# A change to a kernel

A Trainium2 kernel in raw Bass. Each change is traced through the code before it is run; then its result is given, and at the end why.

## The inputs

From the reference program:

~~~python
D_MODEL = 1024
BATCH = 1
SEQ = 1024
DEPTH = 1
HG_HEADS = 4
HG_DK = 128
HG_DV = 128
HG_WIDTH = HG_HEADS * HG_DK
HG_CHUNK = 64
DA_HEADS = 4
DA_HEAD = 64
DA_VDIM = 2 * DA_HEAD
DA_QK_WIDTH = DA_HEADS * 2 * DA_HEAD
DA_WIDTH = DA_HEADS * DA_VDIM
Q_BLOCK = 128
ROPE_THETA = 10000.0
N_GROUPS = 4
EXPERTS_PER_GROUP = 8
N_EXPERTS = N_GROUPS * EXPERTS_PER_GROUP
TOP_K = 2
D_FF_EXPERT = 512
MOE_BLOCK = 128
EPS = 1e-6
IN_COLS = 4 * HG_WIDTH + 2 * DA_QK_WIDTH + DA_WIDTH + 2 * D_MODEL
HEAD_DIM = 64
MIX_WIDTH = D_MODEL
A_HEADS = (MIX_WIDTH // 2) // HEAD_DIM
A_KV_HEADS = 2
A_GROUP = A_HEADS // A_KV_HEADS
B_HEADS = (MIX_WIDTH // 2) // HEAD_DIM
WINDOW = 128
BLOCK = 128
D_FF = 4 * D_MODEL
A_Q_W = A_HEADS * HEAD_DIM
A_KV_W = A_KV_HEADS * HEAD_DIM
B_W = B_HEADS * HEAD_DIM
IN_SPLITS = tuple(np.cumsum([A_Q_W, A_KV_W, A_KV_W, B_W, B_W, B_W]).tolist())
IN_WIDTH = A_Q_W + 2 * A_KV_W + 3 * B_W + B_HEADS
_drawn_inputs = setup_inputs
def setup_inputs(seed=0):
    out = dict(first_inputs(seed))
    for name, value in second_inputs(seed + 1).items():
        if name != "x":
            out[name + "_2"] = value
    return out
def setup_inputs(seed=0):
    import zlib
    import numpy as np
    out = dict(_drawn_inputs(seed))
    spreads = {}
    factors = {'hg_out_norm': 3.116,
     'b_router_group': 3.491,
     'attn_norm_g_2': 5.658,
     'q_norm_a_2': 8.0,
     'k_norm_a_2': 8.0,
     'sink_logits_2': 193.978,
     'q_norm_b_2': 8.0,
     'k_norm_b_2': 8.0,
     'mlp_norm_g_2': 3.506}
    for name, (base, spread) in spreads.items():
        noise = np.random.default_rng([zlib.crc32(name.encode()), seed]).standard_normal(out[name].shape)
        drawn = base * np.exp(spread * noise) if base else spread * noise
        out[name] = __import__('jax').numpy.asarray(drawn.astype(out[name].dtype))
    for name, factor in factors.items():
        out[name] = (out[name] * factor).astype(out[name].dtype)
    return out
~~~

## The kernel

This version passes the check below. Parts that the changes do not touch are left out, as marked.

~~~python
from contextlib import ExitStack
import math
import numpy as np
import concourse.bass as bass
import concourse.mybir as mybir
from concourse.alu_op_type import AluOpType as ALU
ACT = mybir.ActivationFunctionType
AX = mybir.AxisListType
F32, F32R, BF16, I32 = mybir.dt.float32, mybir.dt.float32r, mybir.dt.bfloat16, mybir.dt.int32
P = 128
S, D = 1024, 1024
NT, ND = S // P, D // P
# ... lines 13 to 15 left out
HG_H, HG_D, CHUNK = 4, 128, 64
NCH = S // CHUNK
DA_H, DA_D = 4, 64
# ... lines 19 to 21 left out
TOPK = 2
NBLK = (S * TOPK + NE * (P - 1)) // P
# ... lines 24 to 26 left out
HD, AH, AKV, BH = 64, 8, 2, 8
# ... lines 28 to 31 left out
def chain(eng, sem):
    n = [0]
    def done(ins):
        n[0] += 1
        ins.then_inc(sem, 1)
        return n[0]
    def then(ins):
        eng.wait_ge(sem, done(ins))
# ... lines 40 to 53 left out
class Env:
    def __init__(self, nc, ctx, dram):
# ... lines 56 to 59 left out
        self.pair = [ctx.enter_context(nc.psum_tensor(f"banks{i}", [P, 2 * N], F32)) for i in range(4)]
        self.bank = [self.pair[i // 2][:, i % 2 * N:i % 2 * N + N] for i in range(8)]
# ... lines 62 to 67 left out
        self.xres = at("xres", XRES, [P, NT, D])
        self.ident = at("ident", CONST, [P, P])
# ... lines 70 to 73 left out
    def sem(self, name):
        self.nsem += 1
        self.sems.append(self.nc.alloc_semaphore(name=f"{name}_{self.nsem}"))
        return self.sems[-1]
    def recycle_sems(self):
        self.nc.clear_and_free_semaphores([s for s in self.sems if s not in self.kept_sems])
        self.nc.all_engine_barrier()
        self.sems, self.kept_sems = self.kept_sems, []
class Prelude:
# ... lines 83 to 90 stand in the diff
        self.raw = [at(f"first_raw{i}", kb, [P, ND // 2, N]) for i, kb in enumerate(raw_kb)]
        self.hi, self.lo = at("first_hi", hi_kb, [P, ND, N], F32R), at("first_lo", lo_kb, [P, ND, N], F32R)
# ... lines 93 to 99 stand in the diff
        self.link = sem(link_name)
    def raw_of(self, k):
        return self.raw[k // 4][:, k % 4, :]
    def load_half(self, eng, i):
        src = self.w[4 * i * P:4 * (i + 1) * P, self.cols:self.cols + N].rearrange("(k p) c -> p k c", p=P)
# ... lines 105 to 119 stand in the diff
        return x[:, 4 * h:4 * h + 4, t * P:(t + 1) * P]
    def turned_part(self, t, h):
        return self.v.bank[self.bank(t, h)].rearrange("p (c t) -> p c t", c=4)
    def act_high(self, act, t):
        for h in range(2):
            act.wait_ge(self.turned, 2 * t + h + 1)
            act.activation(self.part(self.v.act_hi, t, h), self.turned_part(t, h), ACT.Copy).then_inc(self.act_hi_done, 1)
    def act_low(self, dve, t):
        for h in range(2):
            dve.wait_ge(self.act_hi_done, 2 * t + h + 1)
            dve.tensor_tensor(self.part(self.v.act_lo, t, h), self.turned_part(t, h), self.part(self.v.act_hi, t, h).bitcast(F32),
                              ALU.subtract).then_inc(self.act_lo_done, 1)
    def root(self, act, t):
# ... lines 133 to 150 stand in the diff
            if t >= 2:
                pe.wait_ge(self.act_lo_done, 2 * (t - 2) + h + 1)
            for c in range(4):
                k = 4 * h + c
                mm = pe.transpose(self.v.bank[self.bank(t, h)][:, c * P:(c + 1) * P], self.xs(t)[:, k * P:(k + 1) * P], self.v.ident[:, :])
            mm.then_inc(self.turned, 1)
    def multiply(self, pe, t):
        rows_ = slice(t * P, (t + 1) * P)
        hi, lo, out = self.v.act_hi, self.v.act_lo, self.v.bank[t % 2][:, :]
        pe.wait_ge(self.act_lo_done, 2 * t + 2)
        if t >= 2:
# ... lines 162 to 172 stand in the diff
        self.turn(pe, 0)
# ... lines 174 to 179 stand in the diff
        self.junk = v.mem.at("junk", FREE + 64, [P, D])
    def xs(self, t):
        return self.v.xres[:, t, :]
    def sync(self, sp):
# ... lines 184 to 191 stand in the diff
            rows_(t)
    def square(self, act, t):
        act.wait_ge(self.rows_in[t], 16)
        if t:
# ... lines 196 to 247 stand in the diff
            act.wait_ge(self.squared, t)
        if t >= self.XS:
# ... lines 250 to 296 stand in the diff
        self.first, self.last, self.b0 = first, last, b0
        self.after = None
        self.units = NT if kind == "nat" else 2 * (cols // P)
class Ring:
    def __init__(self, v):
        self.v = v
        self.landed = [v.sem(f"w_landed{i}") for i in range(RING)]
        self.hi_done, self.lo_done = v.sem("w_hi_done"), v.sem("w_lo_done")
# ... lines 305 to 308 left out
    def high_first(self, act):
        for i in range(RING):
            act.wait_ge(self.landed[i], 16)
            act.activation(self.v.w_hi[:, i, :], self.v.w_raw[:, i, :], ACT.Copy).then_inc(self.hi_done, 1)
    def low_first(self, pool):
        for i in range(RING):
            pool.wait_ge(self.hi_done, i + 1)
            pool.tensor_tensor(self.v.w_lo[:, i, :], self.v.w_raw[:, i, :], self.v.w_hi[:, i, :].bitcast(F32), ALU.subtract).then_inc(self.lo_done, 1)
# ... lines 317 to 319 left out
class LastColumns:
    XS = 4
    def __init__(self, v, w, gain, act, raw_kb, hi_kb, lo_kb, gain_kb, junk_kb, xs_kb, start, free, freed):
        at, sem = v.mem.at, v.sem
        self.v, self.w, self.gain, self.act, self.start, self.free, self.freed = v, w, gain, act, start, free, freed
        self.raw = at("last_raw", raw_kb, [P, ND, N])
        self.hi, self.lo = at("last_hi", hi_kb, [P, ND, N], F32R), at("last_lo", lo_kb, [P, ND, N], F32R)
        self.gain_b, self.junk = at("gain_b", gain_kb, [P, D]), at("junk", junk_kb, [P, D])
        self.xs = at("xs", xs_kb, [P, self.XS, D])
        small = CONST + 5.5
        self.ss, self.ms, self.rt, self.r, self.tmp = (at(f"last_r{i}", small + 0.0625 * i, [P, NT]) for i in range(5))
        self.landed, self.gain_in = [sem(f"last_landed{i}") for i in range(2)], sem("gain_in")
        self.hi_done, self.lo_done = sem("last_hi_done"), sem("last_lo_done")
        self.out_done, self.added, self.squared = sem("last_out"), sem("last_added"), sem("last_squared")
        self.ms_done, self.rt_done, self.xs_done, self.turned = sem("ms_done"), sem("rt_done"), sem("xs_done"), sem("turned")
    def load(self, sp):
# ... lines 336 to 340 left out
        sp.dma_start(self.gain_b[:, :], self.gain.broadcast_to([P, D])).then_inc(self.gain_in, 16)
    def high(self, act):
        for k in range(ND):
            act.wait_ge(self.landed[k // 4], 16)
            act.activation(self.hi[:, k, :], self.raw[:, k, :], ACT.Copy).then_inc(self.hi_done, 1)
    def low(self, pool):
        for k in range(ND):
            pool.wait_ge(self.hi_done, k + 1)
            pool.tensor_tensor(self.lo[:, k, :], self.raw[:, k, :], self.hi[:, k, :].bitcast(F32), ALU.subtract).then_inc(self.lo_done, 1)
    def multiply(self, pe, t):
        hi, lo = self.act
# ... lines 352 to 368 left out
    def square(self, act, t):
        act.wait_ge(self.added, t + 1)
        if t:
            act.wait_ge(self.squared, t)
        act.activation(self.junk[:, :], self.v.xres[:, t, :], ACT.Square, accum_out=self.ss[:, t:t + 1]).then_inc(self.squared, 1)
        act.wait_ge(self.ms_done, t + 1)
        act.activation(self.rt[:, t:t + 1], self.ms[:, t:t + 1], ACT.Sqrt).then_inc(self.rt_done, 1)
    def norm(self, dve, then, t):
        if t == 0:
            dve.wait_ge(self.gain_in, 16)
        c = slice(t, t + 1)
        dve.wait_ge(self.squared, t + 1)
        dve.tensor_scalar(self.ms[:, c], self.ss[:, c], 1.0 / D, EPS, ALU.mult, ALU.add).then_inc(self.ms_done, 1)
        dve.wait_ge(self.rt_done, t + 1)
        inverse_root(dve, then, self.r[:, c], self.ms[:, c], self.rt[:, c], self.tmp[:, c])
        if t >= self.XS:
            dve.wait_ge(self.turned, 2 * (t - self.XS + 1))
        dve.scalar_tensor_tensor(out=self.xs[:, t % self.XS, :], in0=self.v.xres[:, t, :], scalar=self.r[:, c], in1=self.gain_b[:, :],
                                 op0=ALU.mult, op1=ALU.mult).then_inc(self.xs_done, 1)
# ... lines 388 to 401 left out
def dense_stage(v, tiles, dve_program, act_steps=None, act_after=None, sp_before=None, sp_steps=None, sems=None, prelude=None, tail=None, ring=None, head=None):
    nc, sem = v.nc, v.sem
    started = RING if ring else 0
    ring = ring or Ring(v)
    landed, hi_done, lo_done, used = ring.landed, ring.hi_done, ring.lo_done, sem("w_used")
    ready, free = sems
    act_steps, sp_steps = act_steps or {}, sp_steps or {}
    turns = [(tile, range(tile.units), n) for n, tile in enumerate(tiles)]
    with nc.Block() as block:
# ... lines 411 to 440 left out
        def _(act):
            def high(act, i):
                cols = turns[i][0].cols
                act.wait_ge(landed[i % RING], arrived[i])
                if i >= RING:
                    act.wait_ge(*spent[i - RING])
                act.activation(v.w_hi[:, i % RING, :cols], v.w_raw[:, i % RING, :cols], ACT.Copy).then_inc(hi_done, 1)
# ... lines 448 to 461 left out
        def _(pool):
            def low(pool, i):
                cols = turns[i][0].cols
                pool.wait_ge(hi_done, i + 1)
                pool.tensor_tensor(v.w_lo[:, i % RING, :cols], v.w_raw[:, i % RING, :cols],
                                   v.w_hi[:, i % RING, :cols].bitcast(F32), ALU.subtract).then_inc(lo_done, 1)
# ... lines 468 to 483 left out
        def _(pe):
# ... lines 485 to 494 left out
            for i, (tile, units, n) in enumerate(turns):
# ... lines 496 to 498 left out
                hi, lo = tile.act
# ... lines 500 to 528 left out
class Heads:
    def __init__(self, v, name, dst, heads, at_kb):
        at, sem = v.mem.at, v.sem
# ... lines 532 to 534 left out
        self.rt = at(name + "_rt", at_kb + 2.25, [P, NT, heads])
# ... lines 536 to 538 left out
    def take(self, dve, then, bank, t, free):
        x = self.dst(t)
        src = bank.rearrange("p (h d) -> p h d", h=self.h)
        dve.tensor_copy(x, src).then_inc(free, 1)
# ... lines 543 to 549 left out
    def root(self, act):
        act.wait_ge(self.ms_done, 1)
        act.activation(self.rt[:, :, :], self.ss[:, :, :], ACT.Sqrt).then_inc(self.rt_done, 1)
# ... lines 553 to 555 left out
    def scale(self, dve, then, t, gain):
# ... lines 557 to 587 left out
class GateColumns:
    def __init__(self, v):
        at, sem = v.mem.at, v.sem
# ... lines 591 to 593 left out
        self.hi = [at(f"gate_hi{i}", RINGS + 8 + 4 * i, [P, ND, P], F32R) for i in range(2)]
        self.lo = [at(f"gate_lo{i}", RINGS + 16 + 4 * i, [P, ND, P], F32R) for i in range(2)]
        self.staged = at("gate_staged", CONST + 2, [P, 2, N])
        self.landed = [sem(f"gate_w_landed{i}") for i in range(2)]
        self.hi_done, self.lo_done = sem("gate_hi_done"), sem("gate_lo_done")
        self.ready, self.read = sem("gate_ready"), sem("gate_read")
        self.stored = [sem(f"gate_stored{i}") for i in range(2)]
        self.drop_to = 2 * HG_BLOCKS + 12
    def raw_of(self, b):
        return (self.raw[b % 2] if b else self.raw_first)[:, :, :]
# ... lines 604 to 615 left out
    def high(self, act, b):
        act.wait_ge(self.landed[b % 2], 16 * (b // 2 + 1))
        if b >= 2:
            act.wait_ge(self.ready, 2 * (b - 1))
        act.activation(self.hi[b % 2][:, :, :], self.raw_of(b), ACT.Copy).then_inc(self.hi_done, 1)
    def low(self, pool, b):
        pool.wait_ge(self.hi_done, b + 1)
        pool.tensor_tensor(self.lo[b % 2][:, :, :], self.raw_of(b), self.hi[b % 2][:, :, :].bitcast(F32), ALU.subtract).then_inc(self.lo_done, 1)
# ... lines 624 to 651 left out
def project1_stage(v):
    nc, at, sem, d = v.nc, v.mem.at, v.sem, v.d
# ... lines 654 to 664 left out
    SLOTS = 2
# ... lines 666 to 668 left out
    ready, free = sem("bank_ready"), sem("bank_free")
# ... lines 670 to 693 left out
    def rows_of(x):
# ... lines 695 to 718 left out
    def dve_program(dve):
        done, then = chain(dve, link)
        def copy(name, dst):
            for b in range(8):
                n = 8 * index[name] + b + 1
                dve.wait_ge(ready, n)
                dve.tensor_copy(dst(b), v.bank[b][:, :]).then_inc(free, 1)
        MEANWHILE = 4
        def norm(name, heads, gain, before, meanwhile=None):
            n = 8 * index[name]
            for t in range(NT) if n else ():
                dve.wait_ge(ready, n + t + 1)
                heads.take(dve, then, v.bank[t][:, :], t, free)
            dve.wait_ge(free, n + NT)
            for t in range(NT):
                heads.stat(dve, then, t)
            heads.mean(dve)
            heads.inverse(dve, then)
            for t in range(NT):
                heads.scale(dve, then, t, gains[:, gain, :])
                rotate(dve, done, then, heads.dst(t), cos[:, t, :], sin[:, t, :], rot, turned_in)
                dve.wait_ge(turned_in, before + t + 1)
                if meanwhile and t == MEANWHILE:
                    meanwhile()
# ... lines 743 to 750 left out
    dense_stage(v, tiles, dve_program, steps, act_after, sp_before=load_tables, sp_steps={len(tiles) - 1: [first_gate_weights]}, sems=(ready, free),
                head=FirstOfInput(v, ready, free, keep_dq))
def hgrn_stage(v):
    nc, at, sem, d = v.nc, v.mem.at, v.sem, v.d
# ... lines 755 to 768 left out
    ssum, root, inv, itmp = (at(f"o_{n}", small + 0.75 + 0.125 * i, [P, HG_H, NT]) for i, n in enumerate(("ssum", "root", "inv", "tmp")))
# ... lines 770 to 777 left out
    v.hg_kept, v.rows_in = sem("hg_kept"), sem("qk_rows_in")
# ... lines 779 to 781 left out
    def head(x, h):
# ... lines 783 to 787 left out
    with nc.Block() as block:
# ... lines 789 to 892 left out
        def _(dve):
            done, then = chain(dve, link)
# ... lines 895 to 933 left out
            def states(h, half):
                dve.wait_ge(u_done, 2 * h + half + 1)
                for c in range(8 * half, 8 * half + 8):
                    u = own_sum(c)
                    if c == 0:
                        if h:
                            dve.wait_ge(o_done, 2 * h)
                        ins = dve.tensor_copy(st[:, 0, :], u)
                    else:
                        dve.wait_ge(state_done, NCH * h + c)
                        ins = dve.scalar_tensor_tensor(out=st[:, c, :], in0=st[:, c - 1, :], scalar=dec[:, h % 2, c:c + 1], in1=u,
# ... lines 945 to 999 left out
        def _(pe):
            v.gate_matmuls = gates.matmuls(pe)
            done = [0]
# ... lines 1003 to 1062 left out
def diff_attention_stage(v):
    nc, at, sem, d = v.nc, v.mem.at, v.sem, v.d
# ... lines 1065 to 1077 left out
    ssum, root, itmp = (at(f"oda_{i}", small + 0.625 + 0.125 * i, [P, NT, DA_H]) for i in range(3))
# ... lines 1079 to 1089 left out
    weighed, weigh_read, squared = sem("weighed"), sem("weigh_read"), sem("squared")
# ... lines 1091 to 1108 left out
    with nc.Block() as block:
# ... lines 1110 to 1135 left out
        def _(act):
# ... lines 1137 to 1152 left out
            def out(p):
# ... lines 1154 to 1160 left out
                x, scale = out_of(p), inv[:, p % 4, 0:1]
# ... lines 1162 to 1210 left out
        def _(dve):
            done, then = chain(dve, link)
# ... lines 1213 to 1265 left out
        def _(pe):
# ... lines 1267 to 1305 left out
            def weigh(p):
                i, h = units[p]
                free_banks(p)
                if p:
                    pe.wait_ge(weigh_read, p)
                if h == 0:
                    pe.wait_ge(dv_in[i], 16)
                for j in range(i + 1):
                    mm = pe.matmul(out_of(p), aT[:, p % 2, j * P:(j + 1) * P], dv[:, j, h * P:(h + 1) * P],
                                   start=(j == 0), stop=(j == i))
                mm.then_inc(weighed, 1)
# ... lines 1317 to 1338 left out
def turn_rows(v, chunk, order=None, load=None, gains=None, scale=None):
    nc, sem = v.nc, v.sem
    order = order or [(t, h) for t in range(NT) for h in range(2)]
    turned, hi_done, lo_done = sem("turned"), sem("hi_done"), sem("lo_done")
    rows_in = [sem(f"turn_rows_in{t}") for t in range(NT)] if load else None
# ... lines 1344 to 1386 left out
def branch_stage(v):
    nc, at, sem, d = v.nc, v.mem.at, v.sem, v.d
# ... lines 1389 to 1402 left out
    ready, free, link = sem("bank_ready"), sem("bank_free"), sem("dve_link")
# ... lines 1404 to 1406 left out
    m_done, hi_done = sem("m_done"), sem("mix_hi_done")
# ... lines 1408 to 1434 left out
    def dve_program(dve):
        done, then = chain(dve, link)
# ... lines 1437 to 1459 left out
    lo_done = sem("mix_lo_done")
# ... lines 1461 to 1466 left out
    def low(dve, i):
        g, u = i // 4, i % 4
        dve.wait_ge(hi_done, i + 1)
        c, t = 2 * g + u % 2, slice(u // 2 * N, u // 2 * N + N)
        dve.tensor_tensor(v.mix_lo[:, c, t], m[:, i % 2, :], v.mix_hi[:, c, t].bitcast(F32), ALU.subtract).then_inc(lo_done, 1)
# ... lines 1472 to 1483 left out
def router_rows(v, last):
    at, sem, d = v.mem.at, v.sem, v.d
    XS = last.XS
# ... lines 1487 to 1533 left out
        _, then = chain(dve, link)
# ... lines 1535 to 1569 left out
EXPERT_TILES, EXPERT_COLS = 6, 4 * N
N_FIRST = NG + NE8 + NSLOT_BLK + NT + NBLK // 2 + P + NBLK + 2 * NE
def expert_memory(v):
    at, sem = v.mem.at, v.sem
# ... lines 1574 to 1586 left out
def router_stage(v):
    nc, at, sem, d = v.nc, v.mem.at, v.sem, v.d
# ... lines 1589 to 1598 left out
    ss, ms, rt, tmp = (at(f"r{i}", f + 30 + 0.125 * i, [P, NT]) for i in range(4))
    A = [at(f"route{i}", f + 31 + i, [P, NT * NE]) for i in range(12)]
    B = [at(f"small{i}", f + 43 + 0.25 * i, [P, NT * NE8]) for i in range(12)]
    cmp_ = at("cmp", f + 48, [P, NSLOT_BLK * NE])
    before = at("before", f + 57, [P, NT + 1, NE])
    v.e_w = at("e_w", CONST + 2, [P, TOPK, NT])
# ... lines 1605 to 1615 left out
    with nc.Block() as block:
# ... lines 1617 to 1633 left out
        def _(dve):
            done, then = chain(dve, link)
# ... lines 1636 to 1682 left out
            for t in range(NT):
                ins = dve.tensor_tensor(before[:, t + 1, :], before[:, t, :], A[3][:, t * NE:(t + 1) * NE], ALU.add)
# ... lines 1685 to 1728 left out
            y_row, past = A[0][:, 0:NBLK], A[3][:, 0:NBLK]
# ... lines 1730 to 1747 left out
def experts_stage(v):
    nc, at, sem, d = v.nc, v.mem.at, v.sem, v.d
    TILES, SLOTS, COLS = EXPERT_TILES, 4, EXPERT_COLS
    KD, KF = D // P, FF // P
    first_sem = len(v.sems)
    head = v.block2_head = FirstOfBlock2(v)
# ... lines 1754 to 1756 left out
    hi = [at(f"w_hi{s}", o + 8 * s, [P, COLS], F32R) for s in range(SLOTS)]
    lo = [at(f"w_lo{s}", o + 8 * (SLOTS + s), [P, COLS], F32R) for s in range(SLOTS)]
# ... lines 1759 to 1769 left out
    hi_done, lo_done, w_used = sem("w_hi_done"), sem("w_lo_done"), sem("w_used")
    x_in, y_out = [sem(f"x_in{i}") for i in range(2)], v.y_out
    idx_set, idx_seen, x_turned, x_hi, x_lo = (sem(n) for n in ("idx_set", "idx_seen", "x_turned", "x_hi", "x_lo"))
    silu_done, hid_done, h_turned, hidT_hi, hidT_lo, y_read = (sem(n) for n in ("silu_done", "hid_done", "h_turned", "hidT_hi", "hidT_lo", "y_read"))
    y_seen = sem("y_seen")
    PAIR = 2 * TILES
    def loops(eng):
        return eng.value_load(v.turns[0:1, 0:1], min_val=NE // 2 - 1, max_val=NBLK // 2 - 1)
    with nc.Block(no_gpsimd_drain=True) as block:
        @block.sync
        def _(sp):
            n_loops = loops(sp)
# ... lines 1782 to 1785 left out
            def block_loads(i, p, more):
                b = 2 * i + p
                e = expert(bass.ds(b, 1))
                for c in (6, 7):
                    sp.wait_ge(lo_done, PAIR * i + 6 * p + c - TILES + 1)
                    load(e, c, "w2")
                e = expert(bass.ds(b + 1, 1))
                for c in (8, 9):
                    sp.wait_ge(lo_done, PAIR * i + 6 * p + c - TILES + 1)
                    load(e, c, "w3")
                if more:
                    e = expert(bass.ds(b + 2, 1))
                    for c in (10, 11):
                        sp.wait_ge(lo_done, PAIR * i + 6 * p + c - TILES + 1)
# ... lines 1800 to 1805 left out
            for c in (10, 11):
                sp.wait_ge(lo_done, PAIR * n_loops + c - TILES + 1)
                load(e, c, "w2")
            head.load_half(sp, 1)
            head.load_gain(sp)
            sp.wait_ge(x_turned, 4 * n_loops + 4)
            head.load_half(sp, 0)
        @block.gpsimd
        def _(pool):
            n_loops = loops(pool)
            def index(j, slots, count):
                pool.tensor_copy(idx[j][:, :], slots).then_inc(idx_set, 1)
                pool.wait_ge(idx_set, count)
                pool.sem_inc(idx_seen, 1)
# ... lines 1820 to 1827 left out
            def block_rows(i, p, more, count):
                b = 2 * i + p
                if more:
                    pool.wait_ge(x_turned, 2 * b + 2)
                    pool.wait_ge(x_in[p], 16 * i + 16)
# ... lines 1833 to 1842 stand in the diff
                    block_rows(i, p, True, 4 * i + 2 * p + 3)
            for p in range(2):
                block_rows(n_loops, p, False, 4 * n_loops + p + 3)
            for p in range(2):
                pool.wait_ge(y_out[p], 16 * n_loops + 32)
        @block.scalar
        def _(act):
            n_loops = loops(act)
            def high(i, c):
                if c >= 5:
                    act.wait_ge(w_used, PAIR * i + c - SLOTS + 1)
                act.wait_ge(landed[c % TILES], 32 * i + 16 * (c // TILES) + 16)
                act.activation(hi[c % SLOTS][:, :], raw[c % TILES][:, :], ACT.Copy).then_inc(hi_done, 1)
            def x_high(p, count):
                for h in range(2):
                    act.wait_ge(x_turned, count + h + 1)
                    act.activation(xT[p][0][:, 4 * h:4 * h + 4, :], b_x[h].rearrange("p (k t) -> p k t", t=P), ACT.Copy).then_inc(x_hi, 1)
            def gate(n_used):
                act.wait_ge(w_used, n_used)
                act.activation(silu[:, :], b_h1[:, :], ACT.Silu).then_inc(silu_done, 1)
            def h_high(b):
                act.wait_ge(h_turned, b + 1)
                act.activation(hidT[0][:, :, :], b_hT[:, :].rearrange("p (k t) -> p k t", t=P), ACT.Copy).then_inc(hidT_hi, 1)
            def y_copy(p, i, n_used):
                act.wait_ge(w_used, n_used)
                act.wait_ge(y_out[p], 16 * i + 16)
                for h in range(2):
                    act.activation(y[p][:, h * N:(h + 1) * N], b_y[h][:, :], ACT.Copy).then_inc(y_read, 1)
            def plain_block(i, p, more):
                b, c = 2 * i + p, 6 * p
                high(i, c + 5)
                high(i, c + 6)
                high(i, c + 7)
                h_high(b)
                high(i, c + 8)
                high(i, c + 9)
                gate(PAIR * i + c + 6)
                high(i, c + 10)
                y_copy(p, i, PAIR * i + c + 8)
                if more:
                    x_high(p, 2 * b + 4)
            for c in range(2):
                act.wait_ge(landed[c], 16)
                act.activation(hi[c][:, :], raw[c][:, :], ACT.Copy).then_inc(hi_done, 1)
            x_high(0, 0)
            for c in range(2, 4):
                act.wait_ge(landed[c], 16)
                act.activation(hi[c][:, :], raw[c][:, :], ACT.Copy).then_inc(hi_done, 1)
            act.wait_ge(w_used, 1)
            act.wait_ge(landed[4], 16)
            act.activation(hi[0][:, :], raw[4][:, :], ACT.Copy).then_inc(hi_done, 1)
            gate(2)
            x_high(1, 2)
            with act.Fori(0, n_loops) as i:
                act.activation(warm[:, :], v.e_w[:, 0, :], ACT.Silu)
                for p in range(2):
                    plain_block(i, p, True)
            act.activation(warm[:, :], v.e_w[:, 0, :], ACT.Silu)
# ... lines 1901 to 1906 stand in the diff
            n_loops = loops(dve)
            def low(i, c):
                dve.wait_ge(hi_done, PAIR * i + c + 1)
                dve.tensor_tensor(lo[c % SLOTS][:, :], raw[c % TILES][:, :], hi[c % SLOTS][:, :].bitcast(F32), ALU.subtract).then_inc(lo_done, 1)
            def x_low(p, count):
                for h in range(2):
                    dve.wait_ge(x_hi, count + h + 1)
                    dve.tensor_tensor(xT[p][1][:, 4 * h:4 * h + 4, :], b_x[h].rearrange("p (k t) -> p k t", t=P),
                                      xT[p][0][:, 4 * h:4 * h + 4, :].bitcast(F32), ALU.subtract).then_inc(x_lo, 1)
            def times(b, n_used):
                dve.wait_ge(w_used, n_used)
                dve.wait_ge(silu_done, b + 1)
                dve.tensor_tensor(hid[:, :], silu[:, :], b_h3[:, :], ALU.mult).then_inc(hid_done, 1)
            def h_low(b):
                dve.wait_ge(hidT_hi, b + 1)
                dve.tensor_tensor(hidT[1][:, :, :], b_hT[:, :].rearrange("p (k t) -> p k t", t=P), hidT[0][:, :, :].bitcast(F32),
                                  ALU.subtract).then_inc(hidT_lo, 1)
            def plain_block(i, p, more):
                b, c = 2 * i + p, 6 * p
                low(i, c + 5)
                low(i, c + 6)
                times(b, PAIR * i + c + 4)
                low(i, c + 7)
                h_low(b)
                low(i, c + 8)
                low(i, c + 9)
                low(i, c + 10)
                if more:
                    x_low(p, 2 * b + 4)
            dve.sem_inc(hid_done, 1)
            dve.sem_inc(y_read, 2)
            for c in range(2):
                low(0, c)
            x_low(0, 0)
            for c in range(2, 4):
                low(0, c)
            low(0, 4)
            x_low(1, 2)
            with dve.Fori(0, n_loops) as i:
                for p in range(2):
                    plain_block(i, p, True)
            plain_block(n_loops, 0, False)
            b = 2 * n_loops + 1
# ... lines 1950 to 1955 stand in the diff
            def three(out, left, right, first, last):
                pe.matmul(out, left[0], right[0], start=first, stop=False)
                pe.matmul(out, left[0], right[1], start=False, stop=False)
                return pe.matmul(out, left[1], right[0], start=False, stop=last)
            def turn_x(p):
                rows_ = xg[p][:, :].rearrange("p (c k) -> p k c", k=KD)
                for h in range(2):
                    for k in range(4 * h, 4 * h + 4):
                        mm = pe.transpose(b_x[h][:, k % 4 * P:(k % 4 + 1) * P], rows_[:, k, :], v.ident[:, :])
                    mm.then_inc(x_turned, 1)
            def up(i, c, p, bank):
                half = c % 2
                pe.wait_ge(lo_done, PAIR * i + c + 1)
                for k in range(KD // 2):
                    cols, kk = slice(k * N, (k + 1) * N), half * KD // 2 + k
                    mm = three(bank[:, :], [x[:, kk, :] for x in xT[p]], [w[c % SLOTS][:, cols] for w in (hi, lo)], kk == 0, kk == KD - 1)
                mm.then_inc(w_used, 1)
            def turn_h(b):
                pe.wait_ge(hid_done, b + 2)
                rows_ = hid[:, :].rearrange("p (c k) -> p k c", k=KF)
                for k in range(KF):
                    mm = pe.transpose(b_hT[:, k * P:(k + 1) * P], rows_[:, k, :], v.ident[:, :])
                mm.then_inc(h_turned, 1)
            def down(i, c):
                half = c % 2
                pe.wait_ge(lo_done, PAIR * i + c + 1)
# ... lines 1982 to 1985 left out
                mm.then_inc(w_used, 1)
            def plain_block(i, p, turn):
# ... lines 1988 to 2000 left out
                pe.wait_ge(y_read, 2 * b + 2)
# ... lines 2002 to 2026 left out
    v.qa = at("qa", FREE, [P, NT, QA_W])
# ... lines 2028 to 2034 left out
def project2_stage(v):
    nc, at, sem, d = v.nc, v.mem.at, v.sem, v.d
# ... lines 2037 to 2044 left out
    gains = at("gains2", CONST + 3, [P, 4, HD])
# ... lines 2046 to 2050 left out
    heads = {"kva": heads_of("ka", lambda t: v.kvf[:, t, 0:AKV * HD].rearrange(plain, d=HD), AKV),
             "qa": heads_of("qa", lambda t: v.qa[:, t, :].rearrange(plain, d=HD), AH),
             "qb": heads_of("qb", lambda t: v.qb[:, t, :, 0:HD], BH),
             "kb": heads_of("kb", lambda t: v.kb[:, t, :, 0:HD], BH)}
    head = v.block2_head
    ready, free, link, tables = head.ready, head.free, sem("dve_link"), sem("tables")
    saved = sem("xres_saved")
    e_arg, e_done, u_set, ln_done = sem("e_arg"), sem("e_done"), sem("u_set"), sem("ln_done")
    def load_tables(sp):
        for i, name in enumerate(("k_norm_a_2", "q_norm_a_2", "q_norm_b_2", "k_norm_b_2")):
            sp.dma_start(gains[:, i, :], d[name].broadcast_to([P, HD])).then_inc(tables, 16)
        sp.dma_start(bias[:, :], d["b_forget_2"].broadcast_to([P, BH])).then_inc(tables, 16)
    def save_xres(sp):
        sp.wait_ge(head.added, NT)
        sp.dma_start(d["xres"].rearrange("(t p) c -> p t c", p=P), v.xres[:, :, :]).then_inc(saved, 16)
    def forget_exp(act):
        act.wait_ge(e_arg, 1)
        act.activation(e[:, :, :], e[:, :, :], ACT.Exp).then_inc(e_done, 1)
    def forget_ln(act):
        act.wait_ge(u_set, 1)
        act.activation(z[:, :, :], u[:, :, :], ACT.Ln).then_inc(ln_done, 1)
# ... lines 2072 to 2079 stand in the diff
        dve.wait_ge(tables, 80)
        for i in (1, 2):
            then(dve.tensor_scalar(gains[:, i, :], gains[:, i, :], HD ** -0.5, None, ALU.mult))
        dve.wait_ge(free, NT)
        for t in range(NT):
            heads["qa"].stat(dve, then, t)
        heads["qa"].mean(dve)
# ... lines 2087 to 2097 left out
        then(dve.scalar_tensor_tensor(out=dif[:, :, :], in0=u[:, :, :], scalar=-1.0, in1=e[:, :, :], op0=ALU.add, op1=ALU.subtract))
# ... lines 2099 to 2101 left out
        then(dve.tensor_tensor(corr[:, :, :], corr[:, :, :], z[:, :, :], ALU.subtract))
        then(dve.tensor_tensor(v.log_f[:, :, :], v.log_f[:, :, :], corr[:, :, :], ALU.add))
        for i, name in ((1, "qa"), (0, "kva"), (2, "qb"), (3, "kb")):
# ... lines 2105 to 2128 left out
    dense_stage(v, tiles, dve_program, steps, sp_before=load_tables, sp_steps={RING: [save_xres]}, sems=(ready, free), head=head)
# ... lines 2130 to 2141 left out
def attention2_stage(v):
    nc, at, sem, d = v.nc, v.mem.at, v.sem, v.d
# ... lines 2144 to 2177 left out
    weighed, weigh_read = sem("weighed"), sem("weigh_read")
# ... lines 2179 to 2189 left out
    TOP, BOTTOM = slice(0, HD), slice(HD, 2 * HD)
    with nc.Block() as block:
# ... lines 2192 to 2243 left out
        def _(dve):
            done, then = chain(dve, link)
            def prepare(t, step):
                for b, bank in enumerate((LOW, HIGH)):
# ... lines 2248 to 2250 left out
                    if step == 0:
                        lo, hi = q_both[t % 2][BOTTOM, heads, :], q_both[t % 2][TOP, heads, :]
                    elif step == 1:
                        lo, hi = k_both[TOP, heads, tile(t)], k_hi[TOP, heads, tile(t)]
# ... lines 2255 to 2285 left out
            own = v.bank[7][:, 0:NT * BH].rearrange("p (t h) -> p t h", h=BH)
# ... lines 2287 to 2303 left out
            for p, u in enumerate(units):
                dve.wait_ge(scored, p + 1)
                s, q = p % 4, probs[:, p % 3, :]
                if u.window:
# ... lines 2308 to 2312 left out
                    for a in range(HALF):
                        c = slice(a * u.keys, (a + 1) * u.keys)
                        ins = dve.tensor_tensor_reduce(q[:, c], v.pair[p % 2][:, c], alibi[u.g][:, a, 2 * P - u.keys:], 1.0, -3.0e38,
# ... lines 2316 to 2334 left out
        def _(pe):
# ... lines 2336 to 2389 left out
            def weigh(p):
                u = units[p]
                free_banks(p)
                if p >= 2:
                    pe.wait_ge(weigh_read, p - 1)
                for c, j, a, first, last in u.blocks:
                    if u.window:
                        vals = v.kvf[:, j, AKV * HD:2 * AKV * HD]
                    else:
                        vals = v.vb[:, j, u.h // 2 * P:(u.h // 2 + 1) * P]
                    mm = pe.matmul(v.bank[6 + p % 2][:, a * P:(a + 1) * P], aT[:, p % 2, c:c + P], vals, start=first, stop=last)
                mm.then_inc(weighed, 1)
# ... lines 2402 to 2422 left out
    sem, d = v.sem, v.d
# ... lines 2424 to 2427 left out
    ready, free, x_in = sem("bank_ready"), sem("bank_free"), sem("x_in")
# ... lines 2429 to 2440 left out
def mlp_rows(v, last, ready):
    sem = v.sem
    hi_done, lo_done, link = sem("act_hi_done"), sem("act_lo_done"), sem("dve_link")
# ... lines 2444 to 2452 left out
    def scalar(act):
        def high(t):
            for h in range(2):
                act.wait_ge(last.turned, 2 * t + h + 1)
                act.activation(part(v.act_hi, t, h), bank(t, h), ACT.Copy).then_inc(hi_done, 1)
# ... lines 2458 to 2468 left out
    def vector(dve):
        _, then = chain(dve, link)
        def low(t):
            for h in range(2):
                dve.wait_ge(hi_done, 2 * t + h + 1)
                dve.tensor_tensor(part(v.act_lo, t, h), bank(t, h), part(v.act_hi, t, h).bitcast(F32), ALU.subtract).then_inc(lo_done, 1)
# ... lines 2475 to 2498 left out
def mlp_stage(v):
    nc, at, sem, d = v.nc, v.mem.at, v.sem, v.d
    hid = v.mlp_hid
    SLOTS = 7
# ... lines 2503 to 2505 left out
    ready, free = sem("bank_ready"), sem("bank_free")
    squared, hi_done, lo_done, stored = sem("squared"), sem("hid_hi_done"), sem("hid_lo_done"), sem("stored")
# ... lines 2508 to 2510 left out
    def up_part(c, g):
        def run(act):
# ... lines 2513 to 2518 left out
            def high(u):
                i = 16 * c + 8 * g + u
                k, t = place(i)
                act.wait_ge(squared, i + 1)
                act.activation(hid[0][:, k, t], sq[:, i % SLOTS, :], ACT.Copy).then_inc(hi_done, 1)
# ... lines 2524 to 2536 left out
    def dve_program(dve):
        def low(i):
            k, t = place(i)
            dve.wait_ge(hi_done, i + 1)
            dve.tensor_tensor(hid[1][:, k, t], sq[:, i % SLOTS, :], hid[0][:, k, t].bitcast(F32), ALU.subtract).then_inc(lo_done, 1)
# ... lines 2542 to 2632 left out
        elif name not in ("hg_lb",) and a.shape[0] == 1:
# ... lines 2634 to 2648 left out
~~~

## The check

Each version is built for the chip and then run in the instruction-level simulator with its race detector on. The run must end, and the outputs must be finite and agree with the reference within bounds. A version can fail by a data race, a semaphore race, a deadlock, NaN or inf, wrong values, a read of memory that it has not written, or a refusal by the build. The simulator fills memory that was never written with NaN and refuses most reads of bytes that still belong to an earlier tile. The race detector takes semaphore waits and drains, with what follows from them, as order. Queue order serves between TensorE's matmuls and transposes, except in the row-tile case below; on another engine it does not order a compute instruction's write after an earlier compute instruction's read, whatever the distance. It also counts as data races, when nothing orders them, two engines on one PSUM bank and 32-partition quadrant, reads included; two matmuls from different row tiles of one tiling mode into one bank and quadrant; and two Pool instructions in which different Q7 cores both read or both write the same 16 partitions, the cores being counted from each operand's start partition. A wait on an engine's compute instruction covers its earlier compute instructions. Most reads of SBUF or PSUM bytes last written under another tensor's name are refused, padding included.

## Change 1, to the kernel above

~~~diff
--- before.py
+++ after.py
@@ -83,8 +83,7 @@
     def __init__(self, sync, scalar, vector, tensor, ready):
         self.sync, self.scalar, self.vector, self.tensor, self.ready = sync, scalar, vector, tensor, ready
 class FirstColumns:
-    OWN = ND // 2
-    BETWEEN = 2
+    BETWEEN = 3
     def __init__(self, v, w, cols, gain, raw_kb, hi_kb, lo_kb, gain_kb, small_kb, ready, free, link_name):
         at, sem = v.mem.at, v.sem
         self.v, self.w, self.gain, self.cols, self.ready, self.free = v, w, gain, cols, ready, free
@@ -93,7 +92,7 @@
         self.gain_b = at("gain_b", gain_kb, [P, D])
         self.ss, self.ms, self.rt, self.r, self.tmp = (at(f"first_r{i}", small_kb + 0.0625 * i, [P, NT]) for i in range(5))
         self.landed, self.gain_in = [sem(f"first_landed{i}") for i in range(2)], sem("gain_in")
-        self.hi_done, self.own_low, self.pool_low = sem("first_hi_done"), sem("first_own_low"), sem("first_pool_low")
+        self.hi_done, self.lo_done = sem("first_hi_done"), sem("first_lo_done")
         self.rows_in = [sem(f"rows_in{t}") for t in range(NT)]
         self.squared, self.ms_done, self.rt_done, self.xs_done = sem("squared"), sem("ms_done"), sem("rt_done"), sem("xs_done")
         self.turned, self.act_hi_done, self.act_lo_done = sem("turned"), sem("act_hi_done"), sem("act_lo_done")
@@ -105,15 +104,16 @@
         eng.dma_start(self.raw[i][:, :, :], src).then_inc(self.landed[i], 16)
     def load_gain(self, eng):
         eng.dma_start(self.gain_b[:, :], self.gain.broadcast_to([P, D])).then_inc(self.gain_in, 16)
-    def high(self, act):
-        for k in range(ND):
+    def high(self, act, ks):
+        for k in ks:
             act.wait_ge(self.landed[k // 4], 16)
             act.activation(self.hi[:, k, :], self.raw_of(k), ACT.Copy).then_inc(self.hi_done, 1)
-    def low(self, eng, own):
-        done = self.own_low if own else self.pool_low
-        for k in range(self.OWN) if own else range(self.OWN, ND):
-            eng.wait_ge(self.hi_done, k + 1)
-            eng.tensor_tensor(self.lo[:, k, :], self.raw_of(k), self.hi[:, k, :].bitcast(F32), ALU.subtract).then_inc(done, 1)
+    def low(self, dve, ks):
+        for k in ks:
+            dve.wait_ge(self.hi_done, k + 1)
+            dve.tensor_tensor(self.lo[:, k, :], self.raw_of(k), self.hi[:, k, :].bitcast(F32), ALU.subtract).then_inc(self.lo_done, 1)
+    def root_table(self, act):
+        act.activation(self.rt[:, 0:1], self.v.ident[:, 0:1], ACT.Sqrt)
     def bank(self, t, h):
         return 2 + 2 * (t % 2) + h
     def part(self, x, t, h):
@@ -133,18 +133,18 @@
         act.wait_ge(self.ms_done, t + 1)
         act.activation(self.rt[:, t:t + 1], self.ms[:, t:t + 1], ACT.Sqrt).then_inc(self.rt_done, 1)
     def norm(self, dve, then, t, xs):
-        if t == 0:
-            dve.wait_ge(self.gain_in, 16)
         c = slice(t, t + 1)
         dve.wait_ge(self.squared, t + 1)
         dve.tensor_scalar(self.ms[:, c], self.ss[:, c], 1.0 / D, EPS, ALU.mult, ALU.add).then_inc(self.ms_done, 1)
         dve.wait_ge(self.rt_done, t + 1)
         inverse_root(dve, then, self.r[:, c], self.ms[:, c], self.rt[:, c], self.tmp[:, c])
+        if t == 0:
+            dve.wait_ge(self.gain_in, 16)
         dve.scalar_tensor_tensor(out=xs, in0=self.v.xres[:, t, :], scalar=self.r[:, c], in1=self.gain_b[:, :],
                                  op0=ALU.mult, op1=ALU.mult).then_inc(self.xs_done, 1)
-    def take(self, dve, t):
-        dve.wait_ge(self.ready, t + 1)
-        self.copy(dve, t).then_inc(self.free, 1)
+    def take(self, eng, t):
+        eng.wait_ge(self.ready, t + 1)
+        self.copy(eng, t).then_inc(self.free, 1)
     def turn(self, pe, t):
         pe.wait_ge(self.xs_done, t + 1)
         for h in range(2):
@@ -162,11 +162,11 @@
             pe.wait_ge(self.free, t - 1)
         for k in range(ND):
             if t == 0:
-                pe.wait_ge(self.own_low if k < self.OWN else self.pool_low, k % self.OWN + 1)
+                pe.wait_ge(self.lo_done, k + 1)
             pe.matmul(out, hi[:, k, rows_], self.hi[:, k, :], start=(k == 0), stop=False)
             pe.matmul(out, hi[:, k, rows_], self.lo[:, k, :], start=False, stop=False)
             mm = pe.matmul(out, lo[:, k, rows_], self.hi[:, k, :], start=False, stop=(k == ND - 1))
-            if k == self.BETWEEN and t + 1 < NT:
+            if k == (self.BETWEEN if t else self.BETWEEN_FIRST) and t + 1 < NT:
                 self.turn(pe, t + 1)
         mm.then_inc(self.ready, 1)
     def tensor(self, pe):
@@ -174,6 +174,7 @@
         for t in range(NT):
             self.multiply(pe, t)
 class FirstOfInput(FirstColumns):
+    BETWEEN_FIRST = ND - 1
     def __init__(self, v, ready, free, copy):
         super().__init__(v, v.d["w_in"], COL["dq"], v.d["norm_mix"], (FREE, FREE + 8), FREE + 16, FREE + 32, FREE + 72, CONST + 7, ready, free, "input_link")
         self.copy = copy
@@ -184,8 +185,8 @@
         def rows_(t):
             sp.dma_start(self.v.xres[:, t, :], self.v.d["x"][t * P:(t + 1) * P, :]).then_inc(self.rows_in[t], 16)
         rows_(0)
+        self.load_gain(sp)
         self.load_half(sp, 0)
-        self.load_gain(sp)
         rows_(1)
         self.load_half(sp, 1)
         for t in range(2, NT):
@@ -196,52 +197,55 @@
             act.wait_ge(self.squared, t)
         act.activation(self.junk[:, :], self.v.xres[:, t, :], ACT.Square, accum_out=self.ss[:, t:t + 1]).then_inc(self.squared, 1)
     def scalar(self, act):
+        self.root_table(act)
         self.square(act, 0)
         self.root(act, 0)
-        self.high(act)
-        for t in range(NT):
+        self.high(act, range(ND // 2))
+        self.act_high(act, 0)
+        self.square(act, 1)
+        self.high(act, range(ND // 2, ND))
+        self.root(act, 1)
+        for t in range(1, NT):
             if t + 1 < NT:
                 self.square(act, t + 1)
                 self.root(act, t + 1)
             self.act_high(act, t)
     def gpsimd(self, pool):
-        self.low(pool, False)
+        pass
     def vector(self, dve):
         _, then = chain(dve, self.link)
         self.norm(dve, then, 0, self.xs(0))
-        self.low(dve, True)
-        for t in range(NT):
+        self.low(dve, range(ND // 2))
+        self.act_low(dve, 0)
+        self.low(dve, range(ND // 2, ND))
+        self.norm(dve, then, 1, self.xs(1))
+        for t in range(1, NT):
             if t + 1 < NT:
                 self.norm(dve, then, t + 1, self.xs(t + 1))
             self.act_low(dve, t)
-            if t:
-                self.take(dve, t - 1)
+            self.take(dve, t - 1)
         self.take(dve, NT - 1)
 class FirstOfBlock2(FirstColumns):
-    XS, SLOTS = 3, 3
+    XS, SLOTS, BETWEEN_FIRST = 3, 3, FirstColumns.BETWEEN
     def __init__(self, v):
         super().__init__(v, v.d["w_in_2"], COL2["qa"], v.d["attn_norm_g_2"], (RINGS, FREE + 64), FREE + 16, FREE + 32, FREE + 72, CONST + 5.5,
                          v.sem("bank_ready"), v.sem("bank_free"), "block2_link")
         at = v.mem.at
         self.xs_ = at("xs", FREE + 48, [P, self.XS, D])
         self.y = [at(f"y_rows{i}", kb, [P, TOPK, D]) for i, kb in enumerate((RINGS + 8, RINGS + 16, FREE + 64))]
-        self.weighed, self.first_added, self.added = v.sem("weighed"), v.sem("first_added"), v.sem("added")
+        self.added = v.sem("added")
     def xs(self, t):
         return self.xs_[:, t % self.XS, :]
     def y_row(self, t, k):
         return self.y[t % self.SLOTS][:, k, :]
     def sync(self, sp):
         rows_of = self.v.d["y"].rearrange("(k t p) c -> t p k c", p=P, t=NT)
-        for t in range(NT):
+        for k in range(TOPK):
+            sp.dma_start(self.y_row(0, k), rows_of[0, :, k, :]).then_inc(self.rows_in[0], 16)
+        for t in range(1, NT):
             if t >= self.SLOTS:
                 sp.wait_ge(self.added, t - self.SLOTS + 1)
-            elif t == 2:
-                sp.wait_ge(self.pool_low, ND - self.OWN)
             sp.dma_start(self.y[t % self.SLOTS][:, :, :], rows_of[t, :, 0:TOPK, :]).then_inc(self.rows_in[t], 16)
-        sp.wait_ge(self.own_low, self.OWN)
-    def weigh(self, act, t):
-        act.wait_ge(self.rows_in[t], 16)
-        act.activation(self.y_row(t, 0), self.y_row(t, 0), ACT.Copy, scale=self.v.e_w[:, 0, t:t + 1]).then_inc(self.weighed, 1)
     def square(self, act, t):
         act.wait_ge(self.added, t + 1)
         if t:
@@ -250,47 +254,39 @@
             act.wait_ge(self.turned, 2 * (t - self.XS + 1))
         act.activation(self.xs(t), self.v.xres[:, t, :], ACT.Square, accum_out=self.ss[:, t:t + 1]).then_inc(self.squared, 1)
     def scalar(self, act):
-        self.high(act)
+        self.root_table(act)
         self.square(act, 0)
         self.root(act, 0)
-        self.weigh(act, 2)
         for t in range(NT):
             if t + 1 < NT:
                 self.square(act, t + 1)
+            self.act_high(act, t)
+            if t + 1 < NT:
                 self.root(act, t + 1)
-            if t + 3 < NT:
-                self.weigh(act, t + 3)
-            self.act_high(act, t)
+            if t:
+                self.take(act, t - 1)
+        self.take(act, NT - 1)
     def gpsimd(self, pool):
-        self.low(pool, False)
-        for t in range(2, NT):
-            pool.wait_ge(self.weighed, t - 1)
-            x = self.v.xres[:, t, :]
-            pool.tensor_tensor(x, x, self.y_row(t, 0), ALU.add).then_inc(self.first_added, 1)
+        pass
     def vector(self, dve):
         _, then = chain(dve, self.link)
         def add(t):
             x = self.v.xres[:, t, :]
-            dve.wait_ge(self.rows_in[t], 16)
-            if t < 2:
-                then(dve.scalar_tensor_tensor(out=x, in0=self.y_row(t, 0), scalar=self.v.e_w[:, 0, t:t + 1], in1=x, op0=ALU.mult, op1=ALU.add))
-            else:
-                dve.wait_ge(self.first_added, t - 1)
-            dve.scalar_tensor_tensor(out=x, in0=self.y_row(t, 1), scalar=self.v.e_w[:, 1, t:t + 1], in1=x,
-                                     op0=ALU.mult, op1=ALU.add).then_inc(self.added, 1)
-        self.low(dve, True)
+            for k in range(TOPK):
+                dve.wait_ge(self.rows_in[t], 16 * (k + 1 if t == 0 else 1))
+                ins = dve.scalar_tensor_tensor(out=x, in0=self.y_row(t, k), scalar=self.v.e_w[:, k, t:t + 1], in1=x, op0=ALU.mult, op1=ALU.add)
+                if k == 0:
+                    then(ins)
+            ins.then_inc(self.added, 1)
         add(0)
+        self.norm(dve, then, 0, self.xs(0))
         add(1)
-        self.norm(dve, then, 0, self.xs(0))
         for t in range(NT):
+            self.act_low(dve, t)
             if t + 1 < NT:
                 self.norm(dve, then, t + 1, self.xs(t + 1))
             if t + 2 < NT:
                 add(t + 2)
-            self.act_low(dve, t)
-            if t:
-                self.take(dve, t - 1)
-        self.take(dve, NT - 1)
 class Tile:
     def __init__(self, kind, parts, cols, act, k, first, last, b0=0):
         self.kind, self.parts, self.cols, self.act, self.k = kind, parts, cols, act, k
@@ -1833,10 +1829,10 @@
                     index(p, v.slots[:, bass.ds(b + 2, 1), :].rearrange("p o c -> p (o c)"), count)
                     gather(p)
                     count = count + 1
-                pool.wait_ge(y_read, 2 * b + 4)
                 pool.wait_ge(y_out[p], 16 * i + 16)
                 pool.sem_inc(y_seen, 1)
                 index(2 + p, v.slots[:, bass.ds(b, 1), :].rearrange("p o c -> p (o c)"), count)
+                pool.wait_ge(y_read, 2 * b + 4)
                 scatter(p)
             with pool.Fori(0, n_loops) as i:
                 for p in range(2):
@@ -1901,6 +1897,8 @@
             plain_block(n_loops, 0, False)
             high(n_loops, 11)
             h_high(2 * n_loops + 1)
+            act.wait_ge(w_used, PAIR * n_loops + 10)
+            head.high(act, range(ND))
             y_copy(1, n_loops, PAIR * n_loops + 12)
         @block.vector
         def _(dve):
@@ -1950,6 +1948,8 @@
             times(b, PAIR * n_loops + 10)
             low(n_loops, 11)
             h_low(b)
+            dve.wait_ge(w_used, PAIR * n_loops + 12)
+            head.low(dve, range(ND))
         @block.tensor
         def _(pe):
             n_loops = loops(pe)
@@ -2072,8 +2072,9 @@
     steps = {8 + 2: [forget_exp], 8 + 3: [forget_ln]}
     for name, h in heads.items():
         steps.setdefault(8 * index[name] + (4 if name == "kva" else 6), []).append(h.root)
-    def keep_qa(dve, t):
-        return dve.tensor_copy(v.qa[:, t, :].rearrange("p (a g d) -> p g a d", g=AKV, d=HD), v.bank[t % 2].rearrange("p (g a d) -> p g a d", g=AKV, d=HD))
+    def keep_qa(act, t):
+        return act.activation(v.qa[:, t, :].rearrange("p (a g d) -> p g a d", g=AKV, d=HD), v.bank[t % 2].rearrange("p (g a d) -> p g a d", g=AKV, d=HD),
+                              ACT.Copy)
     head.copy = keep_qa
     def dve_program(dve):
         done, then = chain(dve, link)
~~~

### Trace

1. The diff, hunk by hunk.
 - `FirstColumns`: `OWN` goes and `BETWEEN` becomes 3. `own_low` and `pool_low` merge into `lo_done`. `high` and `low` take a range `ks`, and `low` runs on DVE alone. New `root_table` writes `rt[:, 0:1]` from `ident`.
 - `norm`: the `gain_in` wait moves down. `take` accepts any engine. `multiply` waits `lo_done`, and `BETWEEN_FIRST` applies at t = 0.
 - `FirstOfInput`: `BETWEEN_FIRST` = 7, gain loaded earlier, ACT and DVE orders interleaved, Pool idle.
 - `FirstOfBlock2`: weights are no longer split here. `weigh` and the Pool add go. The row 0 load becomes two DMAs on `rows_in[0]`. `add` does both products on DVE. `take` moves to ACT.
 - Experts: Pool's `y_read` wait moves below `index`. `head.high` and `head.low` are appended on ACT and DVE.
 - `keep_qa` becomes an ACT Copy from banks 0/1 to `v.qa`.

2. `root_table` and the later `rt` write. Is the rewrite of column 0 by `root(act, 0)` ordered? `root` waits `ms_done` 1. DVE raises that after `squared` 1, an ACT instruction behind `root_table`, and a wait covers earlier instructions, so it is ordered. The operand `ident` holds 0 and 1, legal for Sqrt. Its first write is in left-out lines; `turn` reads it on PE with only an `xs_done` wait printed, which suggests it is set before the block, but this is not shown.

3. `FirstOfInput`, possible deadlock.
 - ACT: square 0, root 0, high 0-3, act_high 0, square 1, high 4-7, root 1.
 - DVE: norm 0, low 0-3, act_low 0, low 4-7, norm 1.
 - PE: turn 0 (`xs_done` 1), multiply 0 (`act_lo_done` 2, `lo_done` 1..8), then turn 1 at k = 7 (`xs_done` 2).
 act_high 0 needs `turned` 2, which follows norm 0. low 4-7 needs `hi_done` 8, which ACT reaches before root 1. norm 1 raises `ms_done` 2, then waits `rt_done` 2 from root 1. No cycle.
 At t = 1, DVE runs norm 2, act_low 1 (`act_hi_done` 4 from act_high 1, which needs `turned` 4 from turn 1) and take 0 (`ready` 1). Multiply 2 waits `free` 1 from take 0. At t = 7, act_low 7 and take 6 run, then take 7. It closes.

4. The moved gain wait still precedes the first read of `gain_b`, the `scalar_tensor_tensor` at t = 0. The reordered SP loads have separate semaphores. Closed.

5. Pool in experts. Is `idx[2 + p]` rewritten under a running scatter? `pool.wait_ge(y_out[p], 16 * i + 16)` still stands before `index`. Can the next scatter raise `y_out` under ACT's wait in `y_copy`? `scatter(p)` still follows `y_read` 2b+4, which ACT raises after that wait. No wait on `y_seen` is printed.

6. `head.high` in experts writes FREE+16..32 after `w_used` PAIR·n+10, and `head.low` writes FREE+32..48 after PAIR·n+12. The addresses of `raw` and `o` are left out, so overlap cannot be settled. If `raw` were at FREE, slots 2,3 would hold tiles 8,9 and slots 4,5 tiles 10,11, and both waits would fit, since PE uses a tile only after its `lo_done`. No deadlock: SP issues both halves after `lo_done` and `x_turned` 4n+4, neither of which depends on the new work. PE needs nothing from ACT after `h_high`, as high 11 comes before it; `y_copy` merely runs later.

7. Block 2, order of engines. DVE: add 0, norm 0, add 1, then per t act_low t, norm t+1, add t+2. ACT: square 0, root 0, then square t+1, act_high t, root t+1, take t-1. At t = 0: square 1 (`added` 2), act_high 0 (`turned` 2), act_low 0, norm 1, root 1. At t = 1: square 2 needs `added` 3, which add 2 gave; act_high 1 needs `turned` 4, issued by PE at k = 3 of multiply 0 after `xs_done` 2. Multiply 2 waits `free` 1, from take 0 after root 2, with `ready` 1 already raised. square 3 waits `turned` 2 before reusing `xs` slot 0. At t = 7, act_high 7 and take 6 run, then take 7. No cycle.

8. `free` is now raised by ACT (8 times) and later by DVE. Could they mix? The DVE program stops at `dve.wait_ge(free, NT)` before its qa statistics, and PE's early waits reach at most 6. The ACT Copy reads bank t%2 behind `ready` while PE fills the other, writes fp32 SBUF, and has three free dimensions within the 4-D layout. Closed.

9. Removed SP waits. y slot 2 (FREE+64) overlies `raw[1]`, and the ring may overlie `raw[0]`. Both are read by `head.high` and `head.low`, now in the previous block, so the removed waits appear unnecessary if the block's end drains ACT and DVE.

10. The row 0 load:
 `for k in range(TOPK): sp.dma_start(self.y_row(0, k), ...).then_inc(self.rows_in[0], 16)`
 Both DMAs are issued back to back with no wait between them. The reader is `dve.wait_ge(self.rows_in[t], 16 * (k + 1 if t == 0 else 1))`, so for k = 0 it waits for 16 while the total in flight is 32. Is 16 proof that `y_row(0, 0)` landed? The Trainium skill's page on DMA bandwidth and descriptors says that each of the engines a DMA uses adds its own +1, and that with two DMAs in flight on one semaphore the first threshold can pass on the later DMA's early increments, leaving stale partitions. With 10 increments of the first and 6 of the second the wait passes. It says too that completion is not FIFO per issuing engine, so the shared SP queue does not help.

11. Does any other line order it? Before its first read of `y_row(0, 0)`, DVE in this block has only that wait; `then(ins)` waits on DVE's own link. The k = 1 wait for 32 is sound but comes later. `tables` also takes five DMAs on one semaphore, but is awaited only at the full 80. For t ≥ 1 each `rows_in[t]` has one DMA and a wait of 16. So the fault is confined to row 0, k = 0.

12. Weighing. The input stage traces without a cycle, and the experts additions show no printed conflict. The certain finding is the wait for 16 on `rows_in[0]`, which increments of either of two unordered DMAs can meet. It exists on every schedule, since nothing separates the two issues. The read of `y_row(0, 0)` behind it is a data race by consequence, but the ambiguous wait comes first. Second, and only possible, are overlaps at left-out addresses in experts and the unseen setup of `ident`. The forecast is a semaphore race at block 2's first add.

Verdict before the run: it fails with a semaphore race (chance of passing: 17 in 100).

### Result

The version failed with a semaphore race.

~~~text
SemaphoreRace: DVE (I-10979) waits for semaphore $182 rows_in0_193 >= 16, which can be met by SP (I-10622) (incremented it to 16) and also by SP (I-10623) (incremented it to 32): on hardware the wait may pass after either.
~~~

## Trying a fix

Step 10 found this fault. In the message, `rows_in0_193` is `rows_in[0]`, I-10979 is DVE's wait for 16 in `add(0)`, and I-10622 and I-10623 are the `k` = 0 and `k` = 1 loads. Each load needs its own semaphore; both can then stay in flight together.

~~~diff
--- before.py
+++ after.py
@@ -234,5 +234,5 @@
         self.xs_ = at("xs", FREE + 48, [P, self.XS, D])
         self.y = [at(f"y_rows{i}", kb, [P, TOPK, D]) for i, kb in enumerate((RINGS + 8, RINGS + 16, FREE + 64))]
-        self.added = v.sem("added")
+        self.added, self.second_in = v.sem("added"), v.sem("second_in")
     def xs(self, t):
         return self.xs_[:, t % self.XS, :]
@@ -242,5 +242,5 @@
         rows_of = self.v.d["y"].rearrange("(k t p) c -> t p k c", p=P, t=NT)
         for k in range(TOPK):
-            sp.dma_start(self.y_row(0, k), rows_of[0, :, k, :]).then_inc(self.rows_in[0], 16)
+            sp.dma_start(self.y_row(0, k), rows_of[0, :, k, :]).then_inc((self.rows_in[0], self.second_in)[k], 16)
         for t in range(1, NT):
             if t >= self.SLOTS:
@@ -274,5 +274,5 @@
             x = self.v.xres[:, t, :]
             for k in range(TOPK):
-                dve.wait_ge(self.rows_in[t], 16 * (k + 1 if t == 0 else 1))
+                dve.wait_ge(self.second_in if t == 0 and k else self.rows_in[t], 16)
                 ins = dve.scalar_tensor_tensor(out=x, in0=self.y_row(t, k), scalar=self.v.e_w[:, k, t:t + 1], in1=x, op0=ALU.mult, op1=ALU.add)
                 if k == 0:
~~~

Each semaphore now takes one DMA and is awaited at its full 16, so neither wait can be met by the other load. Slot 0 is reloaded only after `added` reaches 1, behind both waits. One semaphore is added where the change removed three, and it is made beside `added`, so it likely survives into block 2 likewise. The main risk left is an overlap of `head.high` or `head.low` at left-out addresses in experts, which this fault may have hidden. Chance of passing: 82 in 100.

The patched version passed the check.

The run confirms the cure: `rows_in[0]` and `second_in` each count one DMA, and both loads stay in flight. Nothing of the change is given up. The patched version was not run on a chip. "Each load needs its own semaphore" is one way, as waiting for 32 before the first read would also do. "Removed three" is a net count: four went and `lo_done` came. That `second_in` survives into block 2 was a guess at left-out lines.

## Why change 1 failed

The deciding rule is in the message and in the Trainium skill's page on DMA bandwidth and descriptors: engines finish independently, and two DMAs in flight on one semaphore can fill a count between them. Before the change one DMA loaded both halves of row 0, so 16 was the full count. A chip would be exposed too: that page reports partitions of a freshly landed chunk read stale in this pattern on trn2.

The trace in hindsight. Steps 10 and 11 decided it, and they hold: the wait for 16 against 32 in flight, and no other order on DVE before the read. The split of 10 and 6 increments is a fair instance of the skill page's arithmetic.

Recounted: `free` waits reach t - 1 = 6 at t = 7; `square` 3 waits `turned` 2; `head.high` and `head.low` in experts wait for 10 and 12 tiles used after `PAIR * n_loops`. Steps 2, 5, 6 and 9 left doubts that the printed lines do not settle: the setup of `ident`, a possible wait on `y_seen`, the addresses of `raw` and `o`, and the ring's place. The patched version leaves the code of all four as it was and passed, so none of those doubts stopped a simulator pass. In step 5 that includes the moved `y_read` wait: `y_seen` is still raised after the `y_out` wait, but now before the `y_read` wait instead of after it. The pass shows no fault there, but it does not show the left-out lines. Step 6 has one detail wrong: `head.load_half(sp, 1)` stands before SP's wait for `x_turned`, so only half 0 is issued behind that wait. The absence of a deadlock does not turn on it.

To carry over. When one load is split into several DMAs, check that no wait asks for a partial sum on a semaphore that both raise while in flight: give each its own semaphore, or wait for the full total before the first read, or issue the later DMA only once the earlier one's increments have been waited for.
